# A change to a kernel

A Trainium2 kernel in raw Bass. Each change is traced through the code before it is run; then its result is given, and at the end why.

## The inputs

From the reference program:

~~~python
D_MODEL = 2048
BATCH = 1
SEQ = 256
DEPTH = 1
N_MEM = 256
D_MIX = D_MODEL
RET_WIDTH = D_MIX // 2
LRU_WIDTH = D_MIX - RET_WIDTH
RET_HEADS = 4
RET_HEAD_DIM = RET_WIDTH // RET_HEADS
RET_CHUNK = 128
ROPE_BASE = 10000.0
LRU_BLOCKS = 8
LRU_BLOCK_DIM = LRU_WIDTH // LRU_BLOCKS
LRU_CONV = 4
LRU_C = 8.0
XA_HEADS = 4
XA_HEAD_DIM = D_MODEL // XA_HEADS
D_FF = 5632
FFN_CONV = 3
EPS = 1e-6
IN_COLS = 4 * RET_WIDTH + 2 * LRU_WIDTH
kernel_name = 'hymba_retention_rglru_block'
~~~

The reference program's inputs, by name, type and shape:

~~~text
x: float32 [1, 256, 2048]
mem: float32 [1, 256, 2048]
positions: int32 [1, 256]
norm1_g: float32 [1, 2048]
w_in: float32 [1, 2048, 6144]
ret_g: float32 [1, 1024]
rg_conv_w: float32 [1, 4, 1024]
rg_conv_b: float32 [1, 1024]
rg_wa: float32 [1, 8, 128, 128]
rg_ba: float32 [1, 8, 128]
rg_wx: float32 [1, 8, 128, 128]
rg_bx: float32 [1, 8, 128]
rg_lambda: float32 [1, 1024]
w_out: float32 [1, 2048, 2048]
norm2_g: float32 [1, 2048]
norm_mem_g: float32 [1, 2048]
xa_wq: float32 [1, 2048, 2048]
xa_wk: float32 [1, 2048, 2048]
xa_wv: float32 [1, 2048, 2048]
xa_wo: float32 [1, 2048, 2048]
norm3_g: float32 [1, 2048]
ffn_w_up: float32 [1, 2048, 11264]
ffn_conv_w: float32 [1, 3, 11264]
ffn_conv_b: float32 [1, 11264]
ffn_w_down: float32 [1, 5632, 2048]
final_g: float32 [2048]
~~~

## The kernel

This version passes the check below. Parts that the changes do not touch are left out, as marked.

~~~python
from contextlib import ExitStack
import numpy as np
import concourse.bass as bass
from concourse import mybir
F32 = mybir.dt.float32
F32R = mybir.dt.float32r
I32 = mybir.dt.int32
ALU = mybir.AluOpType
ACT = mybir.ActivationFunctionType
AX_X = mybir.AxisListType.X
ds = bass.ds
P = 128
D = 2048
T = 256
TT = T // P
KT = D // P
# ... lines 17 to 22 left out
FF = 5632
EPS = 1e-6
NF = FF // P
GF = 4
NG = NF // GF
# ... lines 28 to 34 left out
C_Q = C_OP + 16
C_XO = C_Q + KT
C_F = C_XO + 16
NC = C_F + 2 * NF + NF
W_YU, W_H, W_Q = 0, 16, 40
# ... lines 40 to 45 stand in the diff
O_RETG = 4 * KT
O_CW = O_RETG + R // P
O_CB = O_CW + 4 * LB
O_BA, O_BX, O_LAM = O_CB + LB, O_CB + 2 * LB, O_CB + 3 * LB
O_INV = O_LAM + LB
O_FC = O_INV + 1
NCOL = O_FC + 4 * 2 * NF
class Chain:
    def __init__(self, eng, sem):
        self.eng, self.sem, self.base, self.n, self.reg, self.per = eng, sem, 0, 0, 0, 0
    def value(self):
        return self.reg * self.per + (self.base + self.n)
    def link(self, ins):
        ins.then_inc(self.sem, 1)
        self.n += 1
        self.eng.wait_ge(self.sem, self.value())
    def mark(self, ins):
        ins.then_inc(self.sem, 1)
        self.n += 1
    def wait(self):
        self.eng.wait_ge(self.sem, self.value())
# ... lines 67 to 73 left out
def build(nc, stream, cols, xin, memin, xt_in, memt_in, first_in, pos, gates, decay, ident_in, gfin_in, out):
    with ExitStack() as ctx:
        def sb(name, shape, dt=F32):
            return ctx.enter_context(nc.sbuf_tensor(name, shape, dt))
        def sem(name):
            return ctx.enter_context(nc.semaphore(name))
# ... lines 80 to 82 left out
        xT = sb("xT", [P, KT, 2, T], F32R)
        with ExitStack() as lent:
            lent.enter_context(nc.sbuf_tensor("mix_low", [P, 12, 2, T], F32))
# ... lines 86 to 88 left out
        kT = sb("kT", [P, KT, T])
# ... lines 90 to 97 left out
        tmp = sb("tmp", [P, 7, T])
        ssum = sb("ssum", [P, TT, 8])
        rcol = sb("rcol", [P, 5, TT])
        sm_ = sb("sm_", [P, 8, TT])
# ... lines 102 to 104 left out
        with ExitStack() as early:
            gel, dmask, scrg, scr, vbuf = (early.enter_context(nc.sbuf_tensor(n, shape, F32)) for n, shape in (
# ... lines 107 to 109 left out
        p_head = sb("p_head", [P, 2, 2, T], F32R)
        sb("scr_high", [P, 2, T])
        v_heads = sb("v_heads", [P, 2, TT, XD], F32R)
        mem_rows = [b[:].rearrange("p a b -> p (a b)") for b in (vbuf, gel)]
        lru_t = xres[:, 0, :].rearrange("p (n t) -> p n t", n=LB)
# ... lines 115 to 120 stand in the diff
        first_mem = hl[:].rearrange("p a b -> p (a b)")[:, :KT + T]
        km_rows = vbuf[:, 0, :].rearrange("p (t c) -> p t c", t=TT)
        km_blocks = vbuf[:, 1, :].rearrange("p (q j t b) -> p q j t b", q=4, j=4, t=TT)
        zout = vm
        Q_BANKS = (4, 0, 4, 2)
        rows_of = kT[:, 0:4, :].rearrange("p (t h) c -> p t (h c)", t=TT)
        blocks = kT[:, 4:8, :].rearrange("p q (j t b) -> p q j t b", j=4, t=TT)
        turned = [kT[:, 8 + 4 * i:12 + 4 * i, :] for i in range(2)]
# ... lines 129 to 131 left out
        raw_landed = [sem(f"raw_landed{i}") for i in range(4)]
        hi_done, lo_done, panels_used = sem("hi_done"), sem("lo_done"), sem("panels_used")
        hl_copied = sem("hl_copied")
        half_landed = [sem(f"half_landed{i}") for i in range(2)]
        half_hi, half_lo = sem("half_hi"), sem("half_lo")
        par_in, ident_in_s, pos_in, mask_in, fpar_in = (sem(n) for n in ("par_in", "id_in", "pos_in", "mask_in", "fpar_in"))
        mem_in = [sem(f"mem_in{i}") for i in range(len(MEM_PIECES))]
        mem_rows_in, x_rows_in, halves_set = sem("mem_rows_in"), sem("x_rows_in"), sem("halves_set")
        ones_set = sem("ones_set")
        chain_v, chain_a = sem("chain_v"), sem("chain_a")
        mt_hi, mt_lo = sem("mt_hi"), sem("mt_lo")
        ss_done, ms_ready, rt_ready, diag_ready, row_done, row_read = (
            sem(n) for n in ("ss_done", "ms_ready", "rt_ready", "diag_ready", "row_done", "row_read"))
        x_in, xt_hi, xt_lo = sem("x_in"), sem("xt_hi"), sem("xt_lo")
        km_kept, km_turned, km_moved = sem("km_kept"), sem("km_turned"), sem("km_moved")
        gw_in, un_ready, uc0_done, uc_ready, yn_ready, gates_done, i_ready = (
            sem(n) for n in ("gw_in", "un_ready", "uc0_done", "uc_ready", "yn_ready", "gates_done", "i_ready"))
        trig_r, trig_s, lam_e0, lam_e1 = sem("trig_r"), sem("trig_s"), sem("lam_e0"), sem("lam_e1")
        lru_s, lru_h, lru_hi, lru_lo = sem("lru_s"), sem("lru_h"), sem("lru_hi"), sem("lru_lo")
        qk_ready, s_done, sm_ready, r_done, ssr_done, msr_ready, rtr_ready, rn_ready = (
            sem(n) for n in ("qk_ready", "s_done", "sm_ready", "r_done", "ssr_done", "msr_ready", "rtr_ready", "rn_ready"))
        t_done, ret_o, ret_hi, ret_lo, g_ready, sg_done = (
            sem(n) for n in ("t_done", "ret_o", "ret_hi", "ret_lo", "g_ready", "sg_done"))
        xres_in, gfin_sem = sem("xres_in"), sem("gfin_in")
        stage_ready, stage_squared, stage_turned, stage_moved, nt_tr, nt_hi, nt_lo, tok_scale = (
            sem(n) for n in ("stage_ready", "stage_squared", "stage_turned", "stage_moved", "nt_tr", "nt_hi", "nt_lo", "tok_scale"))
        qT_ready, sc_done, nb_ready, p_ready, pn_ready, pt_done, pT_ready, v_ready, pv_done, ot_hi, ot_lo = (
            sem(n) for n in ("qT_ready", "sc_done", "nb_ready", "p_ready", "pn_ready", "pt_done", "pT_ready", "v_ready",
                             "pv_done", "ot_hi", "ot_lo"))
        q_kept, q_turned, q_moved_act, q_moved_dve = (
# ... lines 162 to 167 stand in the diff
        fin_prod, fin_added, fin_rms, out_sem = sem("fin_prod"), sem("fin_added"), sem("fin_rms"), sem("out_sem")
        out_ready = [sem("out_ready_dve"), sem("out_ready_act")]
        def f32(ap):
            return ap.bitcast(F32)
        def stage(g, tt):
            return xres[:, tt, (g % 4) * CG:(g % 4 + 1) * CG]
# ... lines 174 to 179 stand in the diff
            return bank.rearrange("p (a b) -> p a b", a=2)
        block = ctx.enter_context(nc.Block())
        @block.sync
        def _(sp):
            def load_mem(r):
                k0, k1 = MEM_PIECES[r]
                sp.dma_start(kT[:, k0:k1, :], memt_in[:, k0:k1, :]).then_inc(mem_in[r], 16)
# ... lines 187 to 220 left out
        def _(pe):
# ... lines 222 to 241 left out
            def wide(m, pr, lhs, kts, banks, start, stop, mid=None, before=None):
                for s in range(2):
                    if not before:
                        pe.wait_ge(lo_done, 4 * m + (2 * pr + s + 1))
                    for k in range(2):
                        kt = kts[2 * s + k]
                        if before:
                            before(kt, s, k)
                        w = slice(k * CG, (k + 1) * CG)
                        hi, lo = whi[:, 2 * pr + s, w], wlo[:, 2 * pr + s, w]
                        first, end = start and s + k == 0, stop and s + k == 2
                        for tt in range(TT):
                            x_hi = lhs[:, kt, 0, tt * P:(tt + 1) * P]
                            x_lo = lhs[:, kt, 1, tt * P:(tt + 1) * P]
                            o = ps[:, banks + tt, :]
                            mm(o, x_hi, hi, first, False)
                            mm(o, x_hi, lo, False, False)
                            last = mm(o, x_lo, hi, False, end)
                    last.then_inc(panels_used, 1)
                    if s == 0 and mid:
                        mid()
# ... lines 263 to 267 left out
            def norm_tr(g):
                pe.wait_ge(stage_ready, 2 * g + 2)
                for j in range(4):
                    if j % 2 == 0:
                        pe.wait_ge(nt_lo, 4 * g - 2 + j // 2 * 2)
                    bank = bankA if j < 2 else bankB
                    for tt in range(TT):
                        last = nc.tensor.transpose(bank[:, (j % 2) * T + tt * P:(j % 2) * T + (tt + 1) * P],
                                                   stage(g, tt)[:, j * P:(j + 1) * P], ident[:])
                    if j % 2:
                        last.then_inc(nt_tr, 1)
# ... lines 279 to 305 left out
            for n in range(2, 16):
                g, kp = VM_ORDER[n % 8]
# ... lines 308 to 365 left out
            for half in range(2):
                for n, (g, kp) in enumerate(WIDE_ORDER):
                    k0 = (8, 12, 0, 4)[kp]
                    if half == 0 and n == 1:
                        ret_tr(RH)
                    if half == 0:
                        if kp < 2:
                            pe.wait_ge(lru_lo, 4 * kp + 4)
                        else:
                            pe.wait_ge(ret_lo, 4 * (kp - 1))
                    mid = (lambda: norm_tr(2)) if n == 7 and half else None
# ... lines 377 to 405 left out
            for h in range(XH):
                for n in range(4):
                    mid = None
                    if h == 0:
                        pe.wait_ge(nt_lo, 4 * n + 4)
                        mid = (lambda: norm_tr(3)) if n == 0 else None
                    elif n == 0 and h > 1:
                        mid = lambda: attend(h - 1)
                    elif n > 1:
                        mid = lambda: (scores, probs_tr)[n - 2](h)
                    wide(C_Q // 2 + 2 * h + n // 2, n % 2, xT, range(4 * n, 4 * n + 4), Q_BANKS[h], n == 0, n == 3, mid)
            for half in range(2):
                for n, (g, kp) in enumerate(WIDE_ORDER):
                    if half == 0:
                        pe.wait_ge(ot_lo, 2 * kp + 2)
                    mid = None
                    if half == 0 and n == 0:
# ... lines 423 to 444 stand in the diff
                up_wide(m, 1)
                down(m + 4, g)
            for m in (NC // 2 - 14, NC // 2 - 10):
                up_wide(m, 0)
                up_wide(m, 1)
            down(NC // 2 - 6, NG - 2)
            down(NC // 2 - 4, NG - 1, GF)
# ... lines 452 to 465 left out
        def _(act):
            ch = Chain(act, chain_a)
            A = nc.scalar.activation
            def split(m, pr, s):
                act.wait_ge(raw_landed[2 * pr + s], 16 * m + 32)
                act.wait_ge(panels_used, 4 * m + (2 * pr + s + 1))
                A(whi[:, 2 * pr + s, :], raw[:, 2 * pr + s, :], ACT.Copy).then_inc(hi_done, 1)
            def step(m, pr, do0=None, do1=None, do2=None):
                act.wait_ge(panels_used, 4 * m + (2 * pr + 2))
                if do0:
                    do0()
                split(m, pr, 0)
                if do1:
                    do1()
                split(m, pr, 1)
                if do2:
                    do2()
            def copy_hl(pr):
                A(hl[:, pr, :], ps[:, 4 + pr, T:], ACT.Copy).then_inc(hl_copied, 1)
            def sqrt_ms(n):
                act.wait_ge(ms_ready, n + 1)
                A(sm_[:, 1, :], sm_[:, 0, :], ACT.Sqrt).then_inc(rt_ready, 1)
            def hi_tiles(src, dst, gain, f0, s):
                for j in range(2):
                    A(dst[:, f0 + j, 0, :], src[:, j, :], ACT.Copy,
                      scale=par[:, ds(f0 + (gain + j), 1)]).then_inc(s, 1)
# ... lines 492 to 495 left out
            def mem_hi(r):
                act.wait_ge(mem_in[r], 16)
                for f in range(*MEM_PIECES[r]):
                    A(mixT[:, f, 0, :], mem_tile(f), ACT.Copy, scale=first_mem[:, f:f + 1]).then_inc(mt_hi, 1)
            def first_half(s, half):
                act.wait_ge((half_landed, raw_landed)[half][s], 16)
                w = slice(half * CG, (half + 1) * CG)
                A(whi[:, s, w], raw[:, s, w], ACT.Copy).then_inc((half_hi, hi_done)[half], 1)
            def first(s):
                act.wait_ge(raw_landed[s], 16)
                A(whi[:, s, :], raw[:, s, :], ACT.Copy).then_inc(hi_done, 1)
# ... lines 507 to 520 left out
            def squares_done(n):
                A(sm_[:, 2, :], ssum[:, :, 0], ACT.Copy).then_inc(ss_done, 1)
# ... lines 523 to 526 left out
            def load_mem(r):
                k0, k1 = MEM_PIECES[r]
                act.dma_start(kT[:, k0:k1, :], memt_in[:, k0:k1, :]).then_inc(mem_in[r], 16)
# ... lines 530 to 601 left out
            act.dma_start(dmask[:], decay).then_inc(mask_in, 16)
            def lru_root(n):
                if not isinstance(n, int) or n > 0:
                    act.wait_ge(lru_h, n)
                A(tmp[:, 4, :], lru_t[:, n, :], ACT.Sqrt, scale=-1.0).then_inc(lru_s, 1)
            def lru_part(n):
                act.wait_ge(lru_h, n + 1)
                A(mixT[:, LB + n, 0, :], tmp[:, 5, :], ACT.Copy).then_inc(lru_hi, 1)
# ... lines 610 to 620 left out
            def ret_parts(h1):
                act.wait_ge(ret_o, 2 * h1)
                for e in range(2):
                    A(mixT[:, 2 * (h1 - 1) + e, 0, :], scr[:, 6 + e, :], ACT.Copy).then_inc(ret_hi, 1)
            def ret_squares(h):
                act.wait_ge(r_done, h + 1)
                for it in range(TT):
                    if it:
                        act.wait_ge(ssr_done, 2 * h + 1)
                    A(tmp[:, 6, :], bankB[:, it * RD:(it + 1) * RD], ACT.Square,
                      accum_out=sm_[:, 4, it:it + 1]).then_inc(ssr_done, 1)
            def ret_root(h):
                act.wait_ge(msr_ready, h + 1)
                A(sm_[:, 6, :], sm_[:, 5, :], ACT.Sqrt).then_inc(rtr_ready, 1)
# ... lines 635 to 645 left out
            def stage_squares(g):
                act.wait_ge(stage_ready, 2 * g + 2)
                for tt in range(TT):
                    if g + tt:
                        act.wait_ge(stage_squared, 2 * g + tt)
                    A(junk[:], stage(g, tt), ACT.Square, accum_out=ssum[:, tt, g % 4:g % 4 + 1]).then_inc(stage_squared, 1)
# ... lines 652 to 656 left out
            def move_stage(g, *parts):
                i = 2 * (g // 4) + g % 2
                act.wait_ge(stage_turned, 2 * i + 2)
                for i in parts:
                    for q in range(4):
                        A(st_turned[g % 2][q * 32:(q + 1) * 32].rearrange("p j (t i b) -> p j t i b", t=TT, i=4)[:, :, :, i, :],
                          st_blocks[i * 32:(i + 1) * 32, q], ACT.Copy).then_inc(stage_moved, 1)
# ... lines 664 to 669 stand in the diff
                    step(m + n // 2, n % 2, extra0.get(n), extra.get(n), extra2.get(n))
                step(m + 3, 0, None, None, lambda: stage_squares(g0))
                step(m + 3, 1, None, None, lambda: stage_squares(g1))
                step(m + 4, 0, None, lambda: move_stage(g0, 0), lambda: move_stage(g0, 1))
                step(m + 4, 1, None, lambda: move_stage(g0, 2), lambda: move_stage(g0, 3))
                step(m + 5, 0, None, lambda: [turned_hi(g0, gain, b) for b in range(2)], lambda: move_stage(g1, 0))
# ... lines 676 to 681 stand in the diff
            def exps(h):
                act.wait_ge(nb_ready, h + 1)
                for tt in range(TT):
                    A(scr[:, tt, :], bankA[:, tt * T:(tt + 1) * T], ACT.Exp, scale=sm_[:, 4, tt:tt + 1],
                      bias=sm_[:, 6, tt:tt + 1], accum_out=sm_[:, 7, tt:tt + 1]).then_inc(p_ready, 1)
            def take_values(h1):
                A(v_heads[:, 0], vm[:, :, ds(XD * h1 - XD, XD)], ACT.Copy).then_inc(v_hi_done, 1)
            def probs_hi(h1):
                act.wait_ge(pt_done, h1)
                A(p_head[:, 0], two(bankB), ACT.Copy).then_inc(p_hi_done, 1)
            def keys_hi(h):
                A(k_head[:, 0], kT[:, ds(4 * h, 4), :], ACT.Copy).then_inc(k_hi_done, 1)
            def keep_query(h):
                for tt in range(TT):
                    A(q_rows[:, tt, :], ps[:, Q_BANKS[h] + tt, :], ACT.Copy).then_inc(q_kept, 1)
            def move_query(h, i):
                act.wait_ge(q_turned, 2 * h + 2)
                for q in range(4):
                    A(*q_move(i, q), ACT.Copy).then_inc(q_moved_act, 1)
            def query_hi(h):
                act.wait_ge(q_moved_act, 8 * h + 8)
                act.wait_ge(q_moved_dve, 8 * h + 8)
                A(q_hi[:], tmp[:, 0:4, :], ACT.Copy).then_inc(q_hi_done, 1)
            def out_parts(h1):
                act.wait_ge(pv_done, h1)
                for b in range(2):
                    A(mixT[:, ds(4 * h1 + (2 * b - 4), 2), 0, :], two((bankA, bankB)[b]), ACT.Copy).then_inc(ot_hi, 1)
# ... lines 709 to 725 left out
            def keep_rows(half):
                for tt in range(TT):
                    A(rows_of[:, tt, :], ps[:, 4 + 2 * half + tt, :], ACT.Copy,
                      scale=rcol[:, 3, tt:tt + 1]).then_inc(rows_kept, 1)
            def move_blocks(g, half, i):
                act.wait_ge(blocks_turned, 4 * g + (2 * half + 2))
                for q in range(4):
                    A(turned[half][q * 32:(q + 1) * 32].rearrange("p j (t i b) -> p j t i b", t=TT, i=4)[:, :, :, i, :],
                      blocks[i * 32:(i + 1) * 32, q], ACT.Copy).then_inc(blocks_moved, 1)
            def set_taps(g, half, k0):
                act.wait_ge(blocks_moved, 32 * g + (16 * half + 16))
                for k in (k0, k0 + 1):
                    c = 4 * (8 * g + (2 * k + half)) + O_FC
                    A(conv[half][:, k, :], turned[half][:, k, :], ACT.Identity, scale=par[:, ds(c + 2, 1)],
                      bias=par[:, ds(c + 3, 1)]).then_inc(tap_set, 1)
            def silu4(g):
                act.wait_ge(gate_taps, 4 * g + 4)
                A(conv[0], conv[0], ACT.Silu).then_inc(gate_silu, 1)
# ... lines 744 to 754 stand in the diff
                else:
                    at(0, None, None, (lambda: hidden_hi(g - 1)) if short else None)
                    at(1)
                    at(2)
                at(3, lambda: keep_rows(0))
                at(4, None, lambda: move_blocks(g, 0, 0), lambda: move_blocks(g, 0, 1))
                at(5, (lambda: hidden_hi(g - 1, k0)) if full else None,
                   lambda: move_blocks(g, 0, 2), lambda: move_blocks(g, 0, 3))
                at(6, lambda: set_taps(g, 0, 0), lambda: set_taps(g, 0, 2))
                at(7, lambda: keep_rows(1))
                if downs:
                    at(8, None, lambda: move_blocks(g, 1, 0), lambda: move_blocks(g, 1, 1))
                    at(9, None, lambda: move_blocks(g, 1, 2), lambda: move_blocks(g, 1, 3))
# ... lines 768 to 776 stand in the diff
            ffn_pass(NC // 2 - 10, NG - 1, "full", True, GF)
            for n in range(NCG):
                step(NC // 2 - 4 + n // 2, n % 2, None, None, None if n else lambda: hidden_hi(NG - 1, 2 * GF))
            def squares(n, tt, done):
                act.wait_ge(fin_added, 2 * NCG * (NG - 1) + done + 1)
                if done:
                    act.wait_ge(ss_done, 2 + done)
                A(junk[:], xres[:, tt, n * CG:(n + 1) * CG], ACT.Square,
                  accum_out=ssum[:, tt, n:n + 1]).then_inc(ss_done, 1)
# ... lines 786 to 788 left out
            for tt in range(TT):
# ... lines 790 to 792 left out
                A(sm_[:, 1, tt:tt + 1], sm_[:, 0, tt:tt + 1], ACT.Sqrt).then_inc(rt_ready, 1)
                act.wait_ge(fin_rms, tt + 1)
                for n in (3, 1):
                    z = zout[:, tt, n * CG:(n + 1) * CG]
                    A(z, z, ACT.Copy, scale=rcol[:, 4, tt:tt + 1]).then_inc(out_ready[1], 1)
        @block.vector
        def _(dve):
# ... lines 800 to 805 left out
            def step(m, pr, do0=None, do1=None, do2=None):
                dve.wait_ge(panels_used, 4 * m + (2 * pr + 2))
                if do0:
                    do0()
                split(m, pr, 0)
                if do1:
                    do1()
                split(m, pr, 1)
                if do2:
                    do2()
# ... lines 816 to 818 left out
            def lo_tiles(src, dst, gain, f0, s):
                for j in range(2):
                    V.scalar_tensor_tensor(out=dst[:, f0 + j, 1, :], in0=src[:, j, :],
                                           scalar=par[:, ds(f0 + (gain + j), 1)], in1=f32(dst[:, f0 + j, 0, :]),
                                           op0=ALU.mult, op1=ALU.subtract).then_inc(s, 1)
            def mean_of(src):
                V.tensor_scalar(sm_[:, 0, :], src, 1.0 / D, EPS, ALU.mult, ALU.add).then_inc(ms_ready, 1)
            def inv_root(n):
                dve.wait_ge(rt_ready, n + 1)
# ... lines 828 to 841 left out
            def first_half(s, half):
                dve.wait_ge((half_hi, hi_done)[half], s + 1)
                w = slice(half * CG, (half + 1) * CG)
                ins = V.tensor_tensor(wlo[:, s, w], raw[:, s, w], f32(whi[:, s, w]), ALU.subtract)
                ins.then_inc((half_lo, lo_done)[half], 1)
            def first(s):
# ... lines 848 to 965 left out
            def rotate(d):
# ... lines 967 to 972 left out
                V.tensor_tensor(scr[:, d + 1, :], scr[:, d + 1, :], p2, ALU.add).then_inc(qk_ready, 1)
# ... lines 974 to 977 left out
            def lru_scan(n):
# ... lines 979 to 982 left out
                V.tensor_tensor(tmp[:, 5, :], lru_t[:, n, :], gel[:, n, :], ALU.mult).then_inc(lru_h, 1)
            def lru_split(n):
                dve.wait_ge(lru_hi, n + 1)
                V.tensor_tensor(mixT[:, LB + n, 1, :], tmp[:, 5, :], f32(mixT[:, LB + n, 0, :]), ALU.subtract).then_inc(lru_lo, 1)
# ... lines 987 to 991 left out
            for n in range(8):
                do0 = (lambda: v_out(n - 6)) if n >= 6 else None
# ... lines 994 to 997 left out
            def mask_scores(h):
                dve.wait_ge(s_done, h + 1)
                s0 = scr[:, 4:6, :].rearrange("p a b -> p (a b)")
                V.tensor_tensor(s0[:, :T], bankA[:, :T], dmask[:, h, :], ALU.mult).then_inc(sm_ready, 1)
                V.tensor_tensor(s0[:, T:T + P], bankA[:, T:T + P], dmask[:, h, :P], ALU.mult).then_inc(sm_ready, 1)
            def ret_mean(h):
                dve.wait_ge(ssr_done, 2 * h + 2)
                V.tensor_scalar(sm_[:, 5, :], sm_[:, 4, :], 1.0 / RD, EPS, ALU.mult, ALU.add).then_inc(msr_ready, 1)
# ... lines 1006 to 1026 left out
            def gate_in(h, e, w, pr):
                ch.link(narrow_sum(w, pr, tmp[:, e, :]))
                V.tensor_tensor(scrg[:, e, :], tmp[:, e, :], row[:], ALU.mult).then_inc(g_ready, 1)
# ... lines 1030 to 1048 left out
            def add_stage(g):
                for tt in range(TT):
                    V.tensor_tensor(stage(g, tt), ps[:, 2 * (g % 2) + tt, :], stage(g, tt), ALU.add).then_inc(stage_ready, 1)
            def norm_lo(g, gain):
                for b in range(2):
                    dve.wait_ge(nt_hi, 4 * g + 2 * b + 2)
                    lo_tiles(two((bankA, bankB)[b]), xT, gain, (4 * g + 2 * b) % KT, nt_lo)
            def turn_stage(g):
                i = 2 * (g // 4) + g % 2
                dve.wait_ge(stage_ready, 2 * g + 2)
                if i:
                    dve.wait_ge(stage_moved, 16 * i)
                for tt in range(TT):
                    V.transpose(st_blocks.rearrange("p q j t b -> p t j q b")[:, tt], stage(g, tt)).then_inc(stage_turned, 1)
# ... lines 1063 to 1068 stand in the diff
                    step(m + n // 2, n % 2, extra0.get(n), extra1.get(n), extra2.get(n))
                step(m + 3, 0, lambda: add_stage(g0), None, lambda: turn_stage(g0))
                step(m + 3, 1, lambda: add_stage(g1))
                step(m + 4, 0)
                step(m + 4, 1)
                step(m + 5, 0, None, lambda: turn_stage(g1), lambda: [turned_lo(g0, gain, b) for b in range(2)])
# ... lines 1075 to 1080 stand in the diff
                dve.wait_ge(xres_in, 16)
            def rms_of_stage(n):
                dve.wait_ge(stage_squared, 8 * (n - 1))
                ch.link(V.tensor_reduce(sm_[:, 3, :], ssum[:, :, 0:4], AX_X, ALU.add))
                mean_of(sm_[:, 3, :])
# ... lines 1086 to 1091 left out
            def softmax_max(h):
                dve.wait_ge(sc_done, h + 1)
                ch.link(V.tensor_reduce(sm_[:, 2, :], two(bankA), AX_X, ALU.max))
                V.tensor_tensor(sm_[:, 6, :], sm_[:, 2, :], sm_[:, 5, :], ALU.mult).then_inc(nb_ready, 1)
            def softmax_norm(h):
                dve.wait_ge(p_ready, 2 * h + 2)
                ch.link(V.reciprocal(sm_[:, 3, :], sm_[:, 7, :]))
                for tt in range(TT):
                    V.tensor_scalar(scr[:, tt, :], scr[:, tt, :], sm_[:, 3, tt:tt + 1], None, ALU.mult).then_inc(pn_ready, 1)
# ... lines 1101 to 1126 left out
            def query_lo(h):
                dve.wait_ge(q_hi_done, h + 1)
                V.tensor_tensor(q_lo[:], tmp[:, 0:4, :], f32(q_hi[:]), ALU.subtract).then_inc(qT_ready, 1)
# ... lines 1130 to 1134 left out
                m = C_Q // 2 + 2 * h
                step(m, 0, None, (lambda: out_and_query(h)) if h else q_scale)
                step(m, 1, None, (lambda: values_lo(h)) if h else None, (lambda: softmax_max(h - 1)) if h else lambda: keys_lo(0))
                step(m + 1, 0, (lambda: softmax_norm(h - 1)) if h else None, (lambda: keys_lo(h)) if h else None)
                step(m + 1, 1, (lambda: probs_lo(h)) if h else None, lambda: turn_query(h), lambda: [move_query(h, i) for i in (2, 3)])
# ... lines 1140 to 1150 stand in the diff
                    V.transpose(blocks.rearrange("p q j t b -> p t j q b")[:, tt],
                                rows_of[:, tt, :]).then_inc(blocks_turned, 1)
            def taps4(g, half, k):
                dve.wait_ge(tap_set, 8 * g + (4 * half + k + 1))
                for tap in (1, 0):
                    sh = 2 - tap
                    ins = V.scalar_tensor_tensor(out=conv[half][:, k, sh:], in0=turned[half][:, k, :T - sh],
                                                 scalar=par[:, ds(4 * (8 * g + (2 * k + half)) + (O_FC + tap), 1)],
                                                 in1=conv[half][:, k, sh:], op0=ALU.mult, op1=ALU.add)
                    if tap or half:
                        ch.link(ins)
                if not half:
                    ins.then_inc(gate_taps, 1)
            def hidden(g):
                dve.wait_ge(gate_silu, g + 1)
                V.tensor_tensor(conv[1], conv[0], conv[1], ALU.mult).then_inc(hid4_ready, 1)
            def hidden_lo(g, k0=0):
# ... lines 1168 to 1182 stand in the diff
                    at(2)
                    at(3, None, lambda: turn(g, 0))
                    at(4)
                    at(5)
                at(6, None, lambda: taps4(g, 0, 0), lambda: taps4(g, 0, 1))
                at(7, None, lambda: turn(g, 1), lambda: taps4(g, 0, 2))
                if downs:
                    at(8, lambda: add_down(0), lambda: taps4(g, 0, 3))
                    at(9, lambda: add_down(1))
                    at(10, lambda: add_down(2), lambda: taps4(g, 1, 0), lambda: taps4(g, 1, 1))
                    at(11, lambda: add_down(3), lambda: taps4(g, 1, 2), lambda: taps4(g, 1, 3))
            def add_down(n):
# ... lines 1195 to 1202 stand in the diff
                ffn_pass(C_F // 2 - 2 + 6 * g, g, "short")
            ch.leave(NG - 2)
            ffn_pass(NC // 2 - 14, NG - 2, "short", False)
            ffn_pass(NC // 2 - 10, NG - 1, "full", True, GF)
            for n in range(NCG):
                step(NC // 2 - 4 + n // 2, n % 2, lambda: add_down(n),
                     (lambda: hidden(NG - 1), lambda: hidden_lo(NG - 1, 2 * GF), None, None)[n])
            dve.wait_ge(gfin_sem, 16)
            def times_gain(cg, tiles, done):
                dve.wait_ge(fin_added, 2 * NCG * (NG - 1) + done)
# ... lines 1213 to 1218 left out
            for tt in range(TT):
                for n in (2, 3):
                    dve.wait_ge(fin_prod, 2 * tt + n - 1)
                    x = xres[:, tt, n * CG:(n + 1) * CG]
                    V.tensor_tensor(x, ps[:, 2 * (n % 2) + tt, :], x, ALU.add).then_inc(fin_added, 1)
# ... lines 1224 to 1226 left out
                V.tensor_scalar(sm_[:, 0, tt:tt + 1], sm_[:, 3, tt:tt + 1], 1.0 / D, EPS,
                                ALU.mult, ALU.add).then_inc(ms_ready, 1)
                dve.wait_ge(rt_ready, 5 + tt)
                V.reciprocal(rcol[:, 4, tt:tt + 1], sm_[:, 1, tt:tt + 1]).then_inc(fin_rms, 1)
# ... lines 1231 to 1236 left out
def two_pi_parts():
    rest, parts = 2 * np.pi, []
# ... lines 1239 to 1259 left out
def wide_stream(w, parts=(0, 1, 2, 3), order=WIDE_ORDER):
# ... lines 1261 to 1264 left out
def weight_stream(a):
    w_in = a["w_in"][0]
    q, k, v, g, u, y = (w_in[:, i * R:(i + 1) * R] for i in range(6))
    q, k, g, u, y = (narrow_chunks(w) for w in (q, k, g, u, y))
    yu = np.stack([u, y], 1).reshape(16, P, D)
    heads = np.concatenate([w[2 * h:2 * h + 2] for h in range(RH) for w in (q, k, g)])
    gate, up = (wide_chunks(a["ffn_w_up"][0][:, i * FF:(i + 1) * FF]) for i in range(2))
# ... lines 1272 to 1278 stand in the diff
    s = np.concatenate(parts)
    assert s.shape[0] == NC
    return np.ascontiguousarray(s.reshape(NC, P, 2, PAN).transpose(0, 2, 1, 3)).reshape(2 * NC, P, PAN)
def param_columns(a):
    def tiles(v):
        return v.reshape(-1, P).T
# ... lines 1285 to 1287 left out
    parts = [tiles(a["norm_mem_g"]), tiles(a["norm1_g"]), tiles(a["norm2_g"]), tiles(a["norm3_g"]), tiles(a["ret_g"]),
# ... lines 1289 to 1315 left out
~~~

## The check

Each version is built for the chip and then run in the instruction-level simulator with its race detector on. The run must end, and the outputs must be finite and agree with the reference within bounds. A version can fail by a data race, a semaphore race, a deadlock, NaN or inf, wrong values, a read of memory that it has not written, or a refusal by the build. The simulator fills memory that was never written with NaN and refuses most reads of bytes that still belong to an earlier tile. The race detector takes semaphore waits and drains, with what follows from them, as order. Queue order serves between TensorE's matmuls and transposes, except in the row-tile case below; on another engine it does not order a compute instruction's write after an earlier compute instruction's read, whatever the distance. It also counts as data races, when nothing orders them, two engines on one PSUM bank and 32-partition quadrant, reads included; two matmuls from different row tiles of one tiling mode into one bank and quadrant; and two Pool instructions in which different Q7 cores both read or both write the same 16 partitions, the cores being counted from each operand's start partition. A wait on an engine's compute instruction covers its earlier compute instructions. Most reads of SBUF or PSUM bytes last written under another tensor's name are refused, padding included.

## Change 1, to the kernel above

~~~diff
--- before.py
+++ after.py
@@ -40,6 +40,7 @@
 PAN = 1024
 WIDE_ORDER = ((0, 0), (0, 1), (0, 2), (1, 0), (1, 1), (1, 2), (0, 3), (1, 3))
 VM_ORDER = ((0, 0), (1, 0), (0, 1), (1, 1), (0, 2), (1, 2), (0, 3), (1, 3))
+FIRST_UP = ((0, 0), (0, 1), (1, 0), (1, 1), (0, 2), (0, 3), (1, 2), (1, 3))
 WARM = 9
 MEM_PIECES = ((0, 1), (1, 2), (2, 4), (4, 8), (8, 12), (12, 16))
 O_GM, O_G1, O_G2, O_G3 = 0, KT, 2 * KT, 3 * KT
@@ -115,6 +116,7 @@
         lru_gx = xres[:, 1, :].rearrange("p (n t) -> p n t", n=LB)
         st_blocks = dmask[:].rearrange("p q (j t b) -> p q j t b", j=4, t=TT)
         st_turned = scrg[:], scr[:, 0:4, :]
+        late_blocks = [b.rearrange("p q (j t b) -> p q j t b", j=4, t=TT) for b in (dmask[:], tmp[:, 0:4, :])]
         gfin = gel[:].rearrange("p a b -> p (a b)")
         gw = dmask[:, 0, :]
         xstage = [scr[:, 4 * i:4 * i + 2, :] for i in range(2)]
@@ -162,6 +164,7 @@
             sem(n) for n in ("q_kept", "q_turned", "q_moved_act", "q_moved_dve"))
         q_hi_done, k_hi_done, k_ready, p_hi_done, v_hi_done = (
             sem(n) for n in ("q_hi_done", "k_hi_done", "k_ready", "p_hi_done", "v_hi_done"))
+        late_turned, late_act, late_dve = sem("late_turned"), sem("late_act"), sem("late_dve")
         rows_kept, blocks_turned, blocks_moved, tap_set, gate_taps, gate_silu, hid4_ready, hid4_hi, down_ready = (
             sem(n) for n in ("rows_kept", "blocks_turned", "blocks_moved", "tap_set", "gate_taps", "gate_silu",
                              "hid4_ready", "hid4_hi", "down_ready"))
@@ -174,6 +177,12 @@
         def q_move(i, q):
             return (tmp[q * 32:(q + 1) * 32, 0:4, :].rearrange("p j (t i b) -> p j t i b", t=TT, i=4)[:, :, :, i, :],
                     q_blocks[i * 32:(i + 1) * 32, q])
+        def late_move(i, b, q):
+            return (st_turned[i][q * 32:(q + 1) * 32].rearrange("p j (t i b) -> p j t i b", t=TT, i=4)[:, :, :, b, :],
+                    late_blocks[i][b * 32:(b + 1) * 32, q])
+        def turn_block_move(half, q):
+            return (turned[half][q * 32:(q + 1) * 32].rearrange("p j (t i b) -> p j t i b", t=TT, i=4)[:, :, :, 3, :],
+                    blocks[3 * 32:4 * 32, q])
         def mem_tile(f):
             return kT[:, f, :] if f else first_mem[:, KT:]
         def two(bank):
@@ -423,22 +432,20 @@
                         mid = lambda: attend(XH - 1)
                     elif half == 0 and 2 <= n < 5:
                         mid = lambda: (scores, probs_tr, attend)[n - 2](XH)
-                    elif n == 7 and half:
-                        mid = lambda: norm_tr(6)
                     wide(C_XO // 2 + 4 * half + n // 2, n % 2, mixT, range(4 * kp, 4 * kp + 4), 2 * g, kp == 0, kp == 3, mid)
-            def up_wide(m, half, first=False):
+            def up_wide(m, half):
                 for kp in range(4):
                     n = 4 * half + kp
-                    if first:
-                        pe.wait_ge(nt_lo, KT + 4 * kp + 4)
-                    wide(m + n // 2, n % 2, xT, range(4 * kp, 4 * kp + 4), 4 + 2 * half, kp == 0, kp == 3,
-                         (lambda: norm_tr(7)) if first and kp == 0 else None)
+                    wide(m + n // 2, n % 2, xT, range(4 * kp, 4 * kp + 4), 4 + 2 * half, kp == 0, kp == 3)
+            def up_first(m):
+                for n, (half, kp) in enumerate(FIRST_UP):
+                    pe.wait_ge(nt_lo, KT + 4 * kp + 4)
+                    wide(m + n // 2, n % 2, xT, range(4 * kp, 4 * kp + 4), 4 + 2 * half, kp == 0, kp == 3)
             def down(m, g, k0=0, groups=NCG):
                 pe.wait_ge(down_ready, g)
                 for n in range(groups):
                     wide(m + n // 2, n % 2, mixT, range(k0, k0 + GF), 2 * (n % 2), True, True)
-            up_wide(C_F // 2, 0, True)
-            up_wide(C_F // 2, 1)
+            up_first(C_F // 2)
             with pe.Fori(1, NG - 2) as g:
                 m = C_F // 2 - 2 + 6 * g
                 up_wide(m, 0)
@@ -664,6 +671,16 @@
             def turned_hi(g, gain, b):
                 act.wait_ge(stage_moved, 16 * (2 * (g // 4) + g % 2) + 16)
                 hi_tiles(st_turned[g % 2][:, 2 * b:2 * b + 2, :], xT, gain, (4 * g + 2 * b) % KT, nt_hi)
+            def move_late(i, *parts):
+                act.wait_ge(late_turned, 2 * i + 2)
+                act.wait_ge(nt_lo, KT + 4 * i + 4)
+                for b in parts:
+                    for q in range(4):
+                        A(*late_move(i, b, q), ACT.Copy).then_inc(late_act, 1)
+            def late_hi(i, b):
+                act.wait_ge(late_act, 8 * i + 8)
+                act.wait_ge(late_dve, 8 * i + 8)
+                hi_tiles(st_turned[i][:, 2 * b:2 * b + 2, :], xT, O_G3, 8 + 4 * i + 2 * b, nt_hi)
             def wide_norm(c0, g0, gain, extra, extra2={}, extra0={}):
                 m, g1 = c0 // 2, g0 + 1
                 for n in range(6):
@@ -676,6 +693,10 @@
                 step(m + 5, 1, None, lambda: move_stage(g1, 1), lambda: move_stage(g1, 2))
                 step(m + 6, 0, None, lambda: move_stage(g1, 3), lambda: turned_hi(g1, gain, 0))
                 step(m + 6, 1, None, lambda: turned_hi(g1, gain, 1))
+                if g0:
+                    step(m + 7, 0, None, None, lambda: stage_squares(g0 + 2))
+                    step(m + 7, 1, None, lambda: move_late(0, 0), lambda: move_late(0, 1))
+                    return
                 step(m + 7, 0, None, lambda: norm_hi(g0 + 2, gain), lambda: stage_squares(g0 + 2))
                 step(m + 7, 1, None, lambda: norm_hi(g0 + 3, gain), lambda: (stage_squares(g0 + 3), sqrt_ms(2 + g0 // 4)))
             wide_norm(C_OP, 0, O_G2, {0: lambda: silus(RH)}, {0: lambda: ret_parts(RH)})
@@ -744,11 +765,15 @@
             def hidden_hi(g, k0=0):
                 act.wait_ge(hid4_ready, g + 1)
                 A(mixT[:, k0:k0 + GF, 0, :], conv[1], ACT.Copy).then_inc(hid4_hi, 1)
-            def ffn_pass(m, g, tail=None, downs=True, k0=0):
+            def ffn_pass(m, g, tail=None, downs=True, k0=0, late=None):
                 def at(n, do0=None, do1=None, do2=None):
                     step(m + n // 2, n % 2, do0, do1, do2)
                 full, short = tail == "full", tail == "short"
-                if full:
+                if late:
+                    at(0, late, lambda: move_blocks(g - 1, 1, 0))
+                    at(1, None, lambda: move_blocks(g - 1, 1, 1), lambda: move_blocks(g - 1, 1, 2))
+                    at(2, lambda: set_taps(g - 1, 1, 0), lambda: set_taps(g - 1, 1, 2), lambda: silu4(g - 1))
+                elif full:
                     at(0, None, lambda: move_blocks(g - 1, 1, 0), lambda: move_blocks(g - 1, 1, 1))
                     at(1, None, lambda: move_blocks(g - 1, 1, 2), lambda: move_blocks(g - 1, 1, 3))
                     at(2, lambda: set_taps(g - 1, 1, 0), lambda: set_taps(g - 1, 1, 2), lambda: silu4(g - 1))
@@ -768,9 +793,25 @@
                     at(10, lambda: set_taps(g, 1, 0), lambda: set_taps(g, 1, 2), lambda: silu4(g))
                     at(11)
             act.wait_ge(fpar_in, 16)
-            act.wait_ge(tok_scale, 1)
-            ffn_pass(C_F // 2, 0, None, False)
-            ffn_pass(C_F // 2 + 4, 1, "full")
+            def move_first(i):
+                act.wait_ge(blocks_turned, 2)
+                for q in range(4):
+                    A(turned[0][q * 32:(q + 1) * 32].rearrange("p j (t i b) -> p j t i b", t=TT, i=4)[:, :, :, i, :],
+                      blocks[i * 32:(i + 1) * 32, q], ACT.Copy).then_inc(blocks_moved, 1)
+            def first_pass(m):
+                def at(n, do0=None, do1=None, do2=None):
+                    step(m + n // 2, n % 2, do0, do1, do2)
+                at(0, None, lambda: late_hi(0, 0), lambda: (late_hi(0, 1), stage_squares(7)))
+                at(1, None, lambda: move_late(1, 0), lambda: move_late(1, 1))
+                at(2, None, lambda: late_hi(1, 0), lambda: late_hi(1, 1))
+                at(3, None, lambda: sqrt_ms(3))
+                at(4)
+                act.wait_ge(tok_scale, 1)
+                at(5, None, lambda: keep_rows(0))
+                at(6, None, lambda: move_first(0), lambda: move_first(1))
+                at(7, lambda: move_first(2), lambda: keep_rows(1))
+            first_pass(C_F // 2)
+            ffn_pass(C_F // 2 + 4, 1, "full", True, 0, lambda: (set_taps(0, 0, 0), set_taps(0, 0, 2)))
             with act.Fori(2, NG - 2) as g:
                 ffn_pass(C_F // 2 - 2 + 6 * g, g, "short")
             ffn_pass(NC // 2 - 14, NG - 2, "short", False)
@@ -1063,6 +1104,18 @@
             def turned_lo(g, gain, b):
                 dve.wait_ge(nt_hi, 4 * g + 2 * b + 2)
                 lo_tiles(st_turned[g % 2][:, 2 * b:2 * b + 2, :], xT, gain, (4 * g + 2 * b) % KT, nt_lo)
+            def turn_late(i):
+                dve.wait_ge(stage_ready, 2 * (6 + i) + 2)
+                dve.wait_ge(stage_moved, 64)
+                for tt in range(TT):
+                    V.transpose(late_blocks[i].rearrange("p q j t b -> p t j q b")[:, tt], stage(6 + i, tt)).then_inc(late_turned, 1)
+            def move_late(i, b):
+                dve.wait_ge(late_turned, 2 * i + 2)
+                for q in range(4):
+                    V.tensor_copy(*late_move(i, b, q)).then_inc(late_dve, 1)
+            def late_lo(i, b):
+                dve.wait_ge(nt_hi, KT + 8 + 4 * i + 2 * b + 2)
+                lo_tiles(st_turned[i][:, 2 * b:2 * b + 2, :], xT, O_G3, 8 + 4 * i + 2 * b, nt_lo)
             def wide_norm(c0, g0, gain, extra1, extra2, extra0={}):
                 m, g1 = c0 // 2, g0 + 1
                 for n in range(6):
@@ -1075,6 +1128,10 @@
                 step(m + 5, 1)
                 step(m + 6, 0)
                 step(m + 6, 1, None, lambda: turned_lo(g1, gain, 0), lambda: turned_lo(g1, gain, 1))
+                if g0:
+                    step(m + 7, 0, lambda: add_stage(6), None, lambda: turn_late(0))
+                    step(m + 7, 1, lambda: add_stage(7), lambda: move_late(0, 2), lambda: move_late(0, 3))
+                    return
                 step(m + 7, 0, lambda: add_stage(g0 + 2), lambda: norm_lo(g0 + 2, gain))
                 step(m + 7, 1, lambda: add_stage(g0 + 3), lambda: norm_lo(g0 + 3, gain))
             def wait_xres():
@@ -1140,11 +1197,13 @@
             wide_norm(C_XO, 4, O_G3, {0: lambda: out_and_query(XH), 1: lambda: values_lo(XH)},
                       {1: lambda: softmax_max(XH - 1)}, {2: lambda: softmax_norm(XH - 1), 3: lambda: probs_lo(XH),
                        4: lambda: out_split(XH)})
-            dve.wait_ge(stage_squared, 16)
-            ch.link(V.tensor_reduce(sm_[:, 3, :], ssum[:, :, 0:4], AX_X, ALU.add))
-            mean_of(sm_[:, 3, :])
-            dve.wait_ge(rt_ready, 4)
-            V.reciprocal(rcol[:, 3, :], sm_[:, 1, :]).then_inc(tok_scale, 1)
+            def token_mean():
+                dve.wait_ge(stage_squared, 16)
+                ch.link(V.tensor_reduce(sm_[:, 3, :], ssum[:, :, 0:4], AX_X, ALU.add))
+                mean_of(sm_[:, 3, :])
+            def token_scale():
+                dve.wait_ge(rt_ready, 4)
+                V.reciprocal(rcol[:, 3, :], sm_[:, 1, :]).then_inc(tok_scale, 1)
             def turn(g, half):
                 dve.wait_ge(rows_kept, 4 * g + (2 * half + 2))
                 for tt in range(TT):
@@ -1168,15 +1227,20 @@
                 dve.wait_ge(hid4_hi, g + 1)
                 V.tensor_tensor(mixT[:, k0:k0 + GF, 1, :], conv[1], f32(mixT[:, k0:k0 + GF, 0, :]),
                                 ALU.subtract).then_inc(down_ready, 1)
-            def ffn_pass(m, g, tail=None, downs=True, k0=0):
+            def ffn_pass(m, g, tail=None, downs=True, k0=0, late=None):
                 def at(n, do0=None, do1=None, do2=None):
                     step(m + n // 2, n % 2, do0, do1, do2)
                 full, short = tail == "full", tail == "short"
-                at(0, None, (lambda: taps4(g - 1, 0, 3)) if full else (lambda: hidden(g - 1)) if short else None)
-                at(1, None, (lambda: hidden_lo(g - 1)) if short else None)
+                if late:
+                    at(0, None, late[0], late[1])
+                    at(1, lambda: move_first(1), late[2], lambda: taps4(g - 1, 0, 3))
+                else:
+                    at(0, None, (lambda: taps4(g - 1, 0, 3)) if full else (lambda: hidden(g - 1)) if short else None)
+                    at(1, None, (lambda: hidden_lo(g - 1)) if short else None)
                 if full:
                     at(2, None, lambda: taps4(g - 1, 1, 0), lambda: taps4(g - 1, 1, 1))
-                    at(3, lambda: taps4(g - 1, 1, 2), lambda: turn(g, 0), lambda: taps4(g - 1, 1, 3))
+                    at(3, lambda: taps4(g - 1, 1, 2), lambda: (dve.wait_ge(blocks_moved, 32 * g), turn(g, 0)),
+                       lambda: taps4(g - 1, 1, 3))
                     at(4, None, lambda: hidden(g - 1))
                     at(5, None, None, lambda: hidden_lo(g - 1, k0))
                 else:
@@ -1195,8 +1259,23 @@
                 for tt in range(TT):
                     x = xres[:, tt, n * CG:(n + 1) * CG]
                     V.tensor_tensor(x, ps[:, 2 * (n % 2) + tt, :], x, ALU.add).then_inc(fin_added, 1)
-            ffn_pass(C_F // 2, 0, None, False)
-            ffn_pass(C_F // 2 + 4, 1, "full")
+            def move_first(half):
+                dve.wait_ge(blocks_turned, 2 * half + 2)
+                for q in range(4):
+                    V.tensor_copy(*turn_block_move(half, q)).then_inc(blocks_moved, 1)
+            def first_pass(m):
+                def at(n, do0=None, do1=None, do2=None):
+                    step(m + n // 2, n % 2, do0, do1, do2)
+                at(0, None, lambda: turn_late(1), lambda: [late_lo(0, b) for b in range(2)])
+                at(1, None, lambda: move_late(1, 2), lambda: move_late(1, 3))
+                at(2, token_mean, None, lambda: [late_lo(1, b) for b in range(2)])
+                at(3)
+                at(4, token_scale)
+                at(5, None, lambda: turn(0, 0))
+                at(6, None, lambda: move_first(0))
+                at(7, lambda: dve.wait_ge(blocks_moved, 16), lambda: turn(0, 1))
+            first_pass(C_F // 2)
+            ffn_pass(C_F // 2 + 4, 1, "full", True, 0, [lambda: taps4(0, 0, 0), lambda: taps4(0, 0, 1), lambda: taps4(0, 0, 2)])
             ch.enter(0, 12, 2)
             with dve.Fori(2, NG - 2) as g:
                 ch.reg = g
@@ -1272,7 +1351,8 @@
     down = wide_chunks(a["ffn_w_down"][0])
     ffn = []
     for n in range(NG):
-        ffn += [gate[:, n], up[:, n]] + ([down[n - 1]] if 0 < n < NG - 2 else [])
+        ups = np.stack([gate[:, n], up[:, n]])
+        ffn += [np.stack([ups[i] for i in FIRST_UP]) if n == 0 else ups.reshape(8, P, D)] + ([down[n - 1]] if 0 < n < NG - 2 else [])
     ffn += [down[n] for n in range(NG - 3, NG)]
     parts = [wide_stream(a["xa_wv"][0], order=VM_ORDER), wide_chunks(a["xa_wk"][0]).swapaxes(0, 1).reshape(16, P, D), yu, wide_stream(v), heads,
              wide_stream(a["w_out"][0], (2, 3, 0, 1)), wide_chunks(a["xa_wq"][0]).swapaxes(0, 1).reshape(16, P, D), wide_stream(a["xa_wo"][0])] + ffn
~~~

### Trace

1. Hunks in order.
- `FIRST_UP`: new order of (half, kp) for the first up pass.
- `late_blocks`: views of `dmask` and `tmp[:, 0:4, :]`.
- New semaphores `late_turned`, `late_act`, `late_dve`.
- `late_move`, `turn_block_move`: access patterns on `st_turned`, `late_blocks`, `turned`, `blocks`.
- PE: `norm_tr(6)` and `norm_tr(7)` removed; `up_first` writes banks 4-5 and 6-7 interleaved.
- ACT: `move_late`, `late_hi`; `wide_norm` returns early for g0=4.
- ACT `ffn_pass` gains `late`; `move_first`, `first_pass` added.
- DVE: `turn_late`, `move_late`, `late_lo`; early return in `wide_norm`.
- DVE: `token_mean`, `token_scale`, `late` branch, new `blocks_moved` waits, `move_first`, `first_pass`.
- Host: weight chunks of group 0 reordered by `FIRST_UP`.

2. Counts. `turn_stage` runs for g=0,1,4,5 (i=0..3), so `stage_moved` ends at 64, as `turn_late` expects. `nt_hi` and `nt_lo` stand at 16 after the first `wide_norm` and 24 after groups 4 and 5. `late_lo(0,0)` waits 16+8+2=26, then 28, 30, 32, which the four `late_hi` calls supply. `up_first` waits 20, 24, 20, 24, 28, 32, 28, 32. The numbers agree.

3. DVE `move_late(0, 2)` writes `st_turned[0]` (`scrg`). Who last read it? ACT `turned_hi(4)` did, ahead of the ACT `split` of step (m+6,0), which DVE's `split` follows provided it waits on `hi_done` as `first_half` does; those lines are left out. DVE's own `turned_lo(4)` also read it in step (m+5,0). A DVE write after a DVE read is not ordered by the queue. At step (m+7,1) DVE waits `panels_used`, and ACT has not yet waited on `nt_lo`. But `move_late` waits `late_turned >= 2`, incremented by DVE's own transposes in `turn_late(0)`, and that wait covers every earlier DVE instruction, `turned_lo(4)` included. Closed by that line.

4. ACT `move_late(0, ...)` writes the same buffer. It waits `late_turned >= 2` and `nt_lo >= 20`, covering DVE's reads. Its own earlier reads in `turned_hi(4)` precede `nt_hi`, which `turned_lo` waited on before raising `nt_lo`. Ordered by the chain.

5. `move_late(1, ...)` writes `scr[:, 0:4]`, last read by `turned_hi(5)` and `turned_lo(5)`. ACT waits `nt_lo >= 24`. DVE waits `late_turned >= 4`, its own later instruction, and it had waited `nt_hi >= 24` in `turned_lo`. Both sides hold.

6. `turn_late(0)` writes `dmask` after `stage_moved >= 64`, so ACT's reads of `st_blocks` are over. `turn_late(1)` writes `tmp[:, 0:4]`, last read by `query_hi` and `query_lo`. `query_lo` waited `q_hi_done`, and `stage_ready >= 16` is a wait on DVE's later `add_stage(7)`. `tmp` is read under the name it was written under.

7. `late_act` and `late_dve` each have one writer: 8 per i. `late_hi(0)` waits for 8 of each; `late_hi(1)` for 16. `late_hi` writes `xT` tiles 8..15, last read by the Q projection on PE, long covered by `panels_used`.

8. Deadlock in the first pass, M = `C_F // 2`. Step n on ACT and DVE follows PE wide n. PE wides 0..3 need `nt_lo` up to 24, already met. Wide 4 needs 28 (DVE at(0)), wide 5 needs 32 (DVE at(2)). `token_mean` at DVE at(2) needs `stage_squared >= 16`, given by ACT at(0); `sqrt_ms(3)` at ACT at(3) needs that mean; `token_scale` at DVE at(4) needs the root; ACT waits `tok_scale` after at(4). Each producer sits in an earlier step, so no cycle forms.

9. PSUM. Half 0 finishes at n=5 (`(0, 3)`), half 1 at n=7; `keep_rows(0)` at(5) and `keep_rows(1)` at(7) match. The next pass writes banks 4-5 from its wide 0 and banks 6-7 from its wide 4, whose `lo_done` waits come after ACT splits that follow those copies. `add_stage(6)` and `add_stage(7)` read banks 0-3 while PE writes 4-7.

10. `rows_of` and `blocks`. `keep_rows(1)` overwrites `rows_of`, read by `turn(0,0)`; `move_first` waited `blocks_turned >= 2` beforehand. `turn(0,1)` overwrites `blocks` after `blocks_moved >= 16`.

11. `blocks_moved` now has two writers. For half 0: ACT gives 4+4 at(6), 4 at(7); DVE gives 4 at(6). Total 16. The DVE wait for 16 at at(7) can only be met by these: half-1 moves need `blocks_turned >= 4`, which follows that wait. Unambiguous.

12. ACT's wait in `set_taps(0, 0, 0)` is `blocks_moved >= 16`, at do0 of at(0) in the g=1 pass. Could other increments meet it? ACT's own half-1 moves come after the wait on its queue. DVE's `move_first(1)` sits at do0 of at(1). If those four increments can land before ACT's wait passes, 12+4 is possible only if earlier ones are missing. DVE reaches `move_first(1)` after waiting for 16 itself, so the first 16 are complete. Further, DVE's `late[0]`, `taps4(0, 0, 0)`, waits `tap_set >= 1`, which follows ACT's wait; `late[1]` waits `tap_set >= 2`. The second ACT wait, in `set_taps(0, 0, 2)`, comes after those two taps are issued, yet any value of 16 or more implies the first 16. Also both ACT waits precede ACT's split(0,0), which DVE's split follows before `move_first(1)`.

13. Half 1: ACT `move_blocks(0,1,0..2)` gives 12, DVE `move_first(1)` gives 4; total 32. `set_taps(0, 1, 0)` waits 32 on ACT. The next increments come from ACT's `move_blocks(1,0,*)`, after `blocks_turned >= 6`, after DVE's new wait for `32 * g` = 32. No later increment can substitute. In the last full pass g=10 the wait is 320, the total after ten groups.

14. Overlap of `kT` views. `turned[half]` is `kT[:, 8:16]`, written by DVE and ACT in disjoint columns (i=3 against 0..2). Earlier readers are the `keys_hi` and `keys_lo` of head 3, covered through `blocks_turned` and `rows_kept`. `conv` is defined in lines left out; `set_taps(0,0)` moved later, while `late_lo(1)` reads of `scr` finish at(2) of the first pass, so an alias there would be ordered through `nt_lo`, PE and `panels_used`.

15. Chain count: `ch.enter(0, 12, 2)`. `taps4(0,0,0..2)` move into `late`, `taps4(0,0,3)` stays, `token_mean` keeps one link. The number of links before the loop is unchanged. `taps4(0,0,2)` needs `tap_set >= 3`, given at ACT at(0).

16. `sm_`. `token_mean` writes `sm_[:, 3]` and `sm_[:, 0]`; the earlier DVE reads of `sm_[:, 3]` in `softmax_norm` are covered by DVE self-waits since. `stage_squares(6)` and `(7)` wait 14 and 16 on `stage_ready`, accumulating into columns 2 and 3 of `ssum`.

17. Operand legality. The new `V.tensor_copy` has one SBUF input on 32 partitions starting at `b*32` and an output starting at `q*32`. The Trainium skill page "VectorE: DVE Perf Modes" restricts differing start quadrants for two inputs, and treats a quadrant change of input or output as a held instruction, which runs. The passing DVE queue calls `move_query(h, i)` for i in (2, 3), evidently over `q_move`, with identical shapes; its body is left out. Gains: `late_hi` uses `par[f0 + O_G3 + j]` with f0 = 8..14, equal to `(4*(6 + i) + 2b) % 16`.

18. Host order. `ups[i]` with the tuple (half, kp) picks gate or up chunk kp, matching `up_first`; eight chunks either way.

19. Weighing. No certain fault appeared. The riskiest new access is `turn(0, 1)` and `turn(1, 0)` overwriting `blocks` under a two-writer `blocks_moved`, closed by `dve.wait_ge(blocks_moved, 16)` and `dve.wait_ge(blocks_moved, 32 * g)`. Residual risk lies in waits carried by the removed `norm_tr`, `norm_hi` and `norm_lo` calls and in unseen aliases, which would show as a data race. The forecast is a pass.

Verdict before the run: it passes the check (chance of passing: 66 in 100).

### Result

The version passed the check. It also gave the right result on a Trainium2 chip.

## Why change 1 passed

A near version failed with a data race:

~~~text
RaceCondition: Single-core race (core 0)
WRITE(kT) without proper synchronization with prior op READ(kT) which is DVE instruction #801, but this WRITE is only synchronized with DVE instructions through #799.
Prior Instruction I-8658 : DVE TensorCopy wait:S[blocks_turned]>=2 out=[dt.float32@kT_set+2144:[[4096, 32], [128, 8], [1, 32]]] in=[dt.float32@kT_set+394240:[[4096, 32], [1, 256]]]  update:S[blocks_moved]++1
Current Instruction I-8668 : DVE StreamTranspose wait:S[rows_kept]>=4 out=[dt.float32@kT_set+1024:[[4096, 128], [64, 4], [256, 4], [1, 32]]] in=[dt.float32@kT_set:[[4096, 128], [1, 512]]]  update:S[blocks_turned]++1
~~~

From that version to this one:

~~~diff
--- before.py
+++ after.py
@@ -1240,5 +1240,6 @@
                 if full:
                     at(2, None, lambda: taps4(g - 1, 1, 0), lambda: taps4(g - 1, 1, 1))
-                    at(3, lambda: taps4(g - 1, 1, 2), lambda: turn(g, 0), lambda: taps4(g - 1, 1, 3))
+                    at(3, lambda: taps4(g - 1, 1, 2), lambda: (dve.wait_ge(blocks_moved, 32 * g), turn(g, 0)),
+                       lambda: taps4(g - 1, 1, 3))
                     at(4, None, lambda: hidden(g - 1))
                     at(5, None, None, lambda: hidden_lo(g - 1, k0))
@@ -1273,5 +1274,5 @@
                 at(5, None, lambda: turn(0, 0))
                 at(6, None, lambda: move_first(0))
-                at(7, None, lambda: turn(0, 1))
+                at(7, lambda: dve.wait_ge(blocks_moved, 16), lambda: turn(0, 1))
             first_pass(C_F // 2)
             ffn_pass(C_F // 2 + 4, 1, "full", True, 0, [lambda: taps4(0, 0, 0), lambda: taps4(0, 0, 1), lambda: taps4(0, 0, 2)])
~~~

The weak place is `blocks`, a view of `kT` that DVE now both reads (`move_first`, through `turn_block_move`) and overwrites (`turn`). The rule comes from the statement of the check: off TensorE, queue order does not order a compute instruction's write after an earlier compute instruction's read, and a wait on an engine's compute instruction covers its earlier compute instructions.

The message names the pair. The TensorCopy waiting `blocks_turned>=2` is DVE's `move_first(0)`. The StreamTranspose waiting `rows_kept>=4` is `turn(0, 1)`, since `4 * g + (2 * half + 2)` is 4 for g=0, half=1. That wait orders ACT's `keep_rows`, not DVE's own copies. `dve.wait_ge(blocks_moved, 16)` closes it: 16 is ACT's twelve increments plus DVE's four, and no half-1 move can count before `blocks_turned >= 4`.

`dve.wait_ge(blocks_moved, 32 * g)` stands before `turn(1, 0)`, after `move_first(1)`; 32 is ACT's 24 plus DVE's 8. No run of a version lacking only this wait is shown. The `ch.link` inside `taps4` between the two likely orders that pair already.

In the earlier kernel only ACT's `move_blocks` read `blocks`, and those reads preceded `keep_rows`, so `rows_kept` sufficed. Whether the near version gives wrong values on a chip: not run.

The trace in hindsight. Steps 10, 11 and 19 decided it: they named `dve.wait_ge(blocks_moved, 16)` as the guard of `turn(0, 1)`.

Step 12 is false in "The second ACT wait, in `set_taps(0, 0, 2)`, comes after those two taps are issued": it follows the two ACT activations that raise `tap_set`, and nothing places it after DVE's `taps4(0, 0, 0)` and `taps4(0, 0, 1)`. The step's later argument stands.

Step 9 is false for `add_stage(6)`: it reads banks 0-1 at do0 of step (m+7, 0), when PE can still be on the last wide of `WIDE_ORDER`, `(1, 3)`, which writes banks 2-3, not 4-7. The banks still differ. Step 14 names only head 3 as the earlier reader of `kT[:, 8:16]`; `keys_hi(h)` reads `kT[:, ds(4 * h, 4), :]`, so `turned[0]` was read for head 2 and `turned[1]` for head 3.

Steps 3, 12, 14 and 17 leaned on left-out lines (DVE `split`, `conv`, DVE `move_query`). The result settles these doubts, and step 19's on removed waits and aliases: no race was reported, and the build accepted the new copies.

To carry over. When part of a set of copies moves onto the engine that later overwrites their source, check that the overwrite follows a semaphore wait or an explicit drain covering that engine's own reads; a wait that covers only the other engine's reads no longer orders them.
